# Summing the squared rows of the output projection on GpSimd instead of by a ones-matmul per tile on TensorE

A Trainium2 kernel in raw Bass, reviewed for correctness before it was run.

## The reference

~~~python
import math
import jax, jax.numpy as jnp
from jax import lax
import numpy as np
D_MODEL = 2048
BATCH = 1
SEQ = 256
DEPTH = 1
GRID_W = 64
CTX_LEN = 256
MIX_W = D_MODEL
GDN_W = MIX_W // 2
HYENA_W = MIX_W - GDN_W
GDN_HEADS = 8
GDN_HEAD_DIM = GDN_W // GDN_HEADS
GDN_CONV = 5
GDN_CHUNK = 64
HYENA_CONV = 3
HYENA_EMB = 33
HYENA_FILTER_W = 64
HYENA_DECAY_TARGET = 1e-2
HYENA_FAST_PCT = 0.3
HYENA_SLOW_PCT = 1.5
D_FF = ((8 * D_MODEL // 3 + 255) // 256) * 256
EPS = 1e-6
COL_K = 0
COL_V = COL_K + GDN_W
COL_Q = COL_V + GDN_W
COL_BETA = COL_Q + GDN_W
COL_Z = COL_BETA + 4 * GDN_HEADS
COL_HY = COL_Z + GDN_W
IN_COLS = COL_HY + 3 * HYENA_W
kernel_name = "hybrid_gdn_hyena_prefix_dit_block"
def _rmsnorm(x, g):
    xf = x.astype(jnp.float32)
    y = xf * lax.rsqrt(jnp.mean(xf * xf, axis=-1, keepdims=True) + EPS)
    return (y * g.astype(jnp.float32)).astype(x.dtype)
def _l2norm(x):
    xf = x.astype(jnp.float32)
    return xf * lax.rsqrt(jnp.sum(xf * xf, axis=-1, keepdims=True) + EPS)
def _dwconv(u, w):
    K = w.shape[0]
    pad = K // 2
    L = u.shape[1]
    up = jnp.pad(u, ((0, 0), (pad, pad), (0, 0)))
    out = up[:, 0:L] * w[0]
    for i in range(1, K):
        out = out + up[:, i:i + L] * w[i]
    return out
def _adaln(cvec, w_mod, b_mod):
    m = jax.nn.silu(cvec) @ w_mod + b_mod
    return jnp.split(m[..., None, :], 6, axis=-1)
def _heads(t):
    return t.reshape(t.shape[:-1] + (GDN_HEADS, GDN_HEAD_DIM))
def _gdn_gates(ba, a_log, dt_bias):
    ba = ba.astype(jnp.float32).reshape(ba.shape[:-1] + (2, 2, GDN_HEADS))
    beta = jax.nn.sigmoid(ba[..., 0, :, :])
    g = -jnp.exp(a_log.astype(jnp.float32)) * jax.nn.softplus(ba[..., 1, :, :] + dt_bias.astype(jnp.float32))
    return beta, g
def _to_chunks(t):
    B, L, H = t.shape[:3]
    t = t.reshape((B, L // GDN_CHUNK, GDN_CHUNK, H) + t.shape[3:])
    return jnp.moveaxis(t, (1, 3), (0, 2))
def _gdn_chunks(k, v, beta, g):
    kc, vc, bc, gc = _to_chunks(k), _to_chunks(v), _to_chunks(beta), _to_chunks(g)
    gcum = jnp.cumsum(gc, axis=-1)
    idx = jnp.arange(GDN_CHUNK)
    strict = idx[:, None] > idx[None, :]
    diff = jnp.where(strict, gcum[..., :, None] - gcum[..., None, :], 0.0)
    kk = jnp.einsum('nbhid,nbhjd->nbhij', kc, kc)
    a_strict = jnp.where(strict, bc[..., :, None] * kk * jnp.exp(diff), 0.0)
    lower_unit = a_strict + jnp.eye(GDN_CHUNK, dtype=a_strict.dtype)
    rhs = jnp.concatenate([vc * bc[..., None], kc * (bc * jnp.exp(gcum))[..., None]], axis=-1)
    sol = lax.linalg.triangular_solve(lower_unit, rhs, left_side=True, lower=True, unit_diagonal=True)
    dv = vc.shape[-1]
    return kc, gcum, sol[..., :dv], sol[..., dv:]
def _gdn_scan(kc, gcum, u, w, s0, emit):
    def step(s, xs):
        k_n, g_n, u_n, w_n = xs
        v_new = u_n - jnp.einsum('bhcd,bhde->bhce', w_n, s)
        g_last = g_n[..., -1]
        s_next = s * jnp.exp(g_last)[..., None, None] + jnp.einsum(
            'bhcd,bhce->bhde', k_n * jnp.exp(g_last[..., None] - g_n)[..., None], v_new)
        return s_next, ((s, v_new) if emit else None)
    return lax.scan(step, s0, (kc, gcum, u, w))
def _gdn_direction(q, k, v, beta, g, s0):
    kc, gcum, u, w = _gdn_chunks(k, v, beta, g)
    s_fin, (s_start, v_new) = _gdn_scan(kc, gcum, u, w, s0, True)
    qc = _to_chunks(q)
    idx = jnp.arange(GDN_CHUNK)
    incl = idx[:, None] >= idx[None, :]
    diff = jnp.where(incl, gcum[..., :, None] - gcum[..., None, :], 0.0)
    attn = jnp.where(incl, jnp.einsum('nbhid,nbhjd->nbhij', qc, kc) * jnp.exp(diff), 0.0)
    o = (jnp.einsum('nbhcd,nbhde->nbhce', qc * jnp.exp(gcum)[..., None], s_start)
         + jnp.einsum('nbhij,nbhje->nbhie', attn, v_new))
    N, B, H, C, E = o.shape
    return jnp.moveaxis(o, (0, 2), (1, 3)).reshape(B, N * C, H, E), s_fin
def _gdn_final_state(k, v, beta, g, s0):
    kc, gcum, u, w = _gdn_chunks(k, v, beta, g)
    s_fin, _ = _gdn_scan(kc, gcum, u, w, s0, False)
    return s_fin
def _hyena_filter(L, w1, b1, f1, w2, b2, f2, w3, b3, f3, w4):
    f32 = jnp.float32
    t = jnp.arange(L, dtype=f32)
    t01 = t / max(L - 1, 1)
    bands = (HYENA_EMB - 1) // 2
    freqs = jnp.linspace(1e-4, bands - 1, bands, dtype=f32)
    ang = (2.0 * math.pi / L) * t[:, None] * freqs[None, :]
    z = jnp.concatenate([t01[:, None], jnp.cos(ang), -jnp.sin(ang)], axis=-1)
    h = jnp.sin(f1.astype(f32) * (z @ w1.astype(f32) + b1.astype(f32)))
    h = jnp.sin(f2.astype(f32) * (h @ w2.astype(f32) + b2.astype(f32)))
    h = jnp.sin(f3.astype(f32) * (h @ w3.astype(f32) + b3.astype(f32)))
    h = h @ w4.astype(f32)
    max_decay = math.log(HYENA_DECAY_TARGET) / HYENA_FAST_PCT
    min_decay = math.log(HYENA_DECAY_TARGET) / HYENA_SLOW_PCT
    deltas = jnp.abs(jnp.linspace(min_decay, max_decay, HYENA_W, dtype=f32))
    window = jnp.exp(-t01[:, None] * deltas[None, :])
    return h * jnp.tile(window, (1, 2))
def _long_conv_bidir(u, filt):
    L, C = u.shape[1], u.shape[2]
    hf, hb = filt[:, :C], filt[:, C:]
    taps = jnp.concatenate([hf, jnp.zeros((1, C), filt.dtype), hb[:0:-1]], axis=0)
    U = jnp.fft.rfft(u.astype(jnp.float32), n=2 * L, axis=1)
    K = jnp.fft.rfft(taps, n=2 * L, axis=0)
    y = jnp.fft.irfft(U * K[None], n=2 * L, axis=1)[:, :L]
    return y.astype(u.dtype)
def _mixer(h, s0_f, s0_b, p):
    B, L, _ = h.shape
    proj = h @ p['w_in']
    qkv = jax.nn.silu(_dwconv(proj[..., COL_K:COL_BETA], p['conv_qkv']))
    k = _l2norm(_heads(qkv[..., COL_K:COL_V]))
    v = _heads(qkv[..., COL_V:COL_Q]).astype(jnp.float32)
    q = _l2norm(_heads(qkv[..., COL_Q:COL_BETA])) * (GDN_HEAD_DIM ** -0.5)
    beta, g = _gdn_gates(proj[..., COL_BETA:COL_Z], p['a_log'], p['dt_bias'])
    o_f, s_f = _gdn_direction(q, k, v, beta[:, :, 0], g[:, :, 0], s0_f)
    o_b, s_b = _gdn_direction(jnp.flip(q, 1), jnp.flip(k, 1), jnp.flip(v, 1),
                              jnp.flip(beta[:, :, 1], 1), jnp.flip(g[:, :, 1], 1), s0_b)
    z = jax.nn.silu(_heads(proj[..., COL_Z:COL_HY]).astype(jnp.float32))
    o = _rmsnorm(o_f + jnp.flip(o_b, 1), p['gdn_norm']) * z
    o = o.reshape(B, L, GDN_W).astype(h.dtype)
    hy = _dwconv(proj[..., COL_HY:], p['conv_hy']) + p['conv_hy_b']
    x0, x1, vh = jnp.split(hy, 3, axis=-1)
    uh = x1 * vh
    filt = _hyena_filter(L, p['filt_w1'], p['filt_b1'], p['filt_freq1'], p['filt_w2'], p['filt_b2'],
                         p['filt_freq2'], p['filt_w3'], p['filt_b3'], p['filt_freq3'], p['filt_w4'])
    y = x0 * (_long_conv_bidir(uh, filt) + p['hyena_bias'] * uh)
    out = jnp.concatenate([o, y], axis=-1) @ p['w_out']
    return out, s_f, s_b
def _block(s, mod, s0_f, s0_b, p):
    sh_a, sc_a, g_a, sh_f, sc_f, g_f = mod
    h = _rmsnorm(s, p['norm_pre_mix']) * (1.0 + sc_a) + sh_a
    out, s_f, s_b = _mixer(h, s0_f, s0_b, p)
    s = s + g_a * _rmsnorm(out, p['norm_post_mix'])
    h = _rmsnorm(s, p['norm_pre_ffn']) * (1.0 + sc_f) + sh_f
    ff = (jax.nn.silu(h @ p['w_gate']) * (h @ p['w_up'])) @ p['w_down']
    s = s + g_f * _rmsnorm(ff, p['norm_post_ffn'])
    return s, s_f, s_b
def _context_states(ctx, mod, p):
    sh_a, sc_a = mod[0], mod[1]
    h = _rmsnorm(ctx, p['norm_pre_mix']) * (1.0 + sc_a) + sh_a
    kv = jax.nn.silu(_dwconv(h @ p['w_in'][:, COL_K:COL_Q], p['conv_qkv'][:, COL_K:COL_Q]))
    k = _l2norm(_heads(kv[..., :GDN_W]))
    v = _heads(kv[..., GDN_W:]).astype(jnp.float32)
    beta, g = _gdn_gates(h @ p['w_in'][:, COL_BETA:COL_Z], p['a_log'], p['dt_bias'])
    s0 = jnp.zeros((ctx.shape[0], GDN_HEADS, GDN_HEAD_DIM, GDN_HEAD_DIM), jnp.float32)
    s_f = _gdn_final_state(k, v, beta[:, :, 0], g[:, :, 0], s0)
    s_b = _gdn_final_state(jnp.flip(k, 1), jnp.flip(v, 1), jnp.flip(beta[:, :, 1], 1), jnp.flip(g[:, :, 1], 1), s0)
    return s_f, s_b
def setup_inputs(seed: int = 0) -> dict:
    key = jax.random.key(seed)
    ks = jax.random.split(key, 34)
    f32 = jnp.float32
    D, NL = D_MODEL, DEPTH
    def nrm(k, shape, scale):
        return jax.random.normal(k, shape, f32) * scale
    dt = jnp.exp(jax.random.uniform(ks[13], (NL, 2, GDN_HEADS), f32, math.log(1e-3), math.log(1e-1)))
    return {
        'x': nrm(ks[0], (BATCH, SEQ, D), 1.0),
        'c': nrm(ks[1], (BATCH, D), 1.0),
        'ctx': nrm(ks[2], (BATCH, CTX_LEN, D), 1.0),
        'c_ctx': nrm(ks[3], (D,), 1.0),
        'w_mod': nrm(ks[4], (NL, D, 6 * D), 0.5 * D ** -0.5),
        'b_mod': nrm(ks[5], (NL, 6 * D), 0.02),
        'norm_pre_mix': 1.0 + nrm(ks[6], (NL, D), 0.05),
        'norm_post_mix': 1.0 + nrm(ks[7], (NL, D), 0.05),
        'norm_pre_ffn': 1.0 + nrm(ks[8], (NL, D), 0.05),
        'norm_post_ffn': 1.0 + nrm(ks[9], (NL, D), 0.05),
        'w_in': nrm(ks[10], (NL, D, IN_COLS), D ** -0.5),
        'conv_qkv': nrm(ks[11], (NL, GDN_CONV, 3 * GDN_W), GDN_CONV ** -0.5),
        'a_log': jnp.log(jax.random.uniform(ks[12], (NL, 2, GDN_HEADS), f32, 1.0, 16.0)),
        'dt_bias': dt + jnp.log(-jnp.expm1(-dt)),
        'gdn_norm': 1.0 + nrm(ks[14], (NL, GDN_HEAD_DIM), 0.05),
        'conv_hy': nrm(ks[15], (NL, HYENA_CONV, 3 * HYENA_W), HYENA_CONV ** -0.5),
        'conv_hy_b': nrm(ks[16], (NL, 3 * HYENA_W), 0.02),
        'filt_w1': nrm(ks[17], (NL, HYENA_EMB, HYENA_FILTER_W), HYENA_EMB ** -0.5),
        'filt_b1': nrm(ks[18], (NL, HYENA_FILTER_W), 0.02),
        'filt_freq1': 1.0 + nrm(ks[19], (NL, HYENA_FILTER_W), 0.05),
        'filt_w2': nrm(ks[20], (NL, HYENA_FILTER_W, HYENA_FILTER_W), HYENA_FILTER_W ** -0.5),
        'filt_b2': nrm(ks[21], (NL, HYENA_FILTER_W), 0.02),
        'filt_freq2': 1.0 + nrm(ks[22], (NL, HYENA_FILTER_W), 0.05),
        'filt_w3': nrm(ks[23], (NL, HYENA_FILTER_W, HYENA_FILTER_W), HYENA_FILTER_W ** -0.5),
        'filt_b3': nrm(ks[24], (NL, HYENA_FILTER_W), 0.02),
        'filt_freq3': 1.0 + nrm(ks[25], (NL, HYENA_FILTER_W), 0.05),
        'filt_w4': nrm(ks[26], (NL, HYENA_FILTER_W, 2 * HYENA_W), 0.02),
        'hyena_bias': nrm(ks[27], (NL, HYENA_W), 1.0),
        'w_out': nrm(ks[28], (NL, MIX_W, D), MIX_W ** -0.5),
        'w_gate': nrm(ks[29], (NL, D, D_FF), D ** -0.5),
        'w_up': nrm(ks[30], (NL, D, D_FF), D ** -0.5),
        'w_down': nrm(ks[31], (NL, D_FF, D), D_FF ** -0.5),
    }
def reference(x, c, ctx, c_ctx, w_mod, b_mod, norm_pre_mix, norm_post_mix, norm_pre_ffn, norm_post_ffn,
              w_in, conv_qkv, a_log, dt_bias, gdn_norm, conv_hy, conv_hy_b,
              filt_w1, filt_b1, filt_freq1, filt_w2, filt_b2, filt_freq2, filt_w3, filt_b3, filt_freq3, filt_w4,
              hyena_bias, w_out, w_gate, w_up, w_down):
    for layer in range(DEPTH):
        p = {
            'norm_pre_mix': norm_pre_mix[layer], 'norm_post_mix': norm_post_mix[layer],
            'norm_pre_ffn': norm_pre_ffn[layer], 'norm_post_ffn': norm_post_ffn[layer],
            'w_in': w_in[layer], 'conv_qkv': conv_qkv[layer], 'a_log': a_log[layer], 'dt_bias': dt_bias[layer],
            'gdn_norm': gdn_norm[layer], 'conv_hy': conv_hy[layer], 'conv_hy_b': conv_hy_b[layer],
            'filt_w1': filt_w1[layer], 'filt_b1': filt_b1[layer], 'filt_freq1': filt_freq1[layer],
            'filt_w2': filt_w2[layer], 'filt_b2': filt_b2[layer], 'filt_freq2': filt_freq2[layer],
            'filt_w3': filt_w3[layer], 'filt_b3': filt_b3[layer], 'filt_freq3': filt_freq3[layer],
            'filt_w4': filt_w4[layer], 'hyena_bias': hyena_bias[layer], 'w_out': w_out[layer],
            'w_gate': w_gate[layer], 'w_up': w_up[layer], 'w_down': w_down[layer],
        }
        mod_x = _adaln(c, w_mod[layer], b_mod[layer])
        mod_c = _adaln(c_ctx[None], w_mod[layer], b_mod[layer])
        if layer + 1 < DEPTH:
            s0 = jnp.zeros((ctx.shape[0], GDN_HEADS, GDN_HEAD_DIM, GDN_HEAD_DIM), jnp.float32)
            ctx, s_f, s_b = _block(ctx, mod_c, s0, s0, p)
        else:
            s_f, s_b = _context_states(ctx, mod_c, p)
        x, _, _ = _block(x, mod_x, s_f, s_b, p)
    return x
_drawn_inputs = setup_inputs
def setup_inputs(seed=0):
    import zlib
    import numpy as np
    out = dict(_drawn_inputs(seed))
    spreads = {}
    factors = {'ctx': 4.404,
     'c_ctx': 7.879,
     'norm_post_mix': 3.475,
     'norm_pre_ffn': 2.855,
     'norm_post_ffn': 3.787,
     'gdn_norm': 8.0,
     'conv_hy_b': 5.956,
     'filt_b1': 8.0,
     'filt_freq1': 8.0,
     'filt_b2': 8.0,
     'filt_freq2': 8.0,
     'filt_b3': 8.0,
     'filt_freq3': 8.0}
    for name, (base, spread) in spreads.items():
        noise = np.random.default_rng([zlib.crc32(name.encode()), seed]).standard_normal(out[name].shape)
        drawn = base * np.exp(spread * noise) if base else spread * noise
        out[name] = __import__('jax').numpy.asarray(drawn.astype(out[name].dtype))
    for name, factor in factors.items():
        out[name] = (out[name] * factor).astype(out[name].dtype)
    return out
~~~

## The kernel before

This version passed the check below.

Parts that the change does not touch are left out, as marked.

~~~python
from contextlib import ExitStack
import numpy as np
import concourse.bass as bass
from concourse import mybir
F32 = mybir.dt.float32
F32R = mybir.dt.float32r
BF16 = mybir.dt.bfloat16
I32 = mybir.dt.int32
ALU = mybir.AluOpType
ACT = mybir.ActivationFunctionType
P = 128
D = 2048
KT_N = D // P
SEQ = 256
TOK = 512
CH = 128
NCHUNK = TOK // CH
HEADS = 8
HD = 128
HY_CH = 1024
FF = 5632
FF_T = FF // P
EPS = 1e-6
KW, HW_ = 5, 3
EMB = 33
FW = 64
PI_IN = float(np.nextafter(np.float32(np.pi), np.float32(0)))
TWO_PI = (6.28125, float(np.float32(round((2 * np.pi - 6.28125) * 2 ** 20) / 2 ** 20)))
TWO_PI += (2 * np.pi - sum(TWO_PI),)
TILE = 2048
ORDER = ((2, 3, 0, 1), (3, 2, 1, 0))
LEVELS = (1, 2, 4, 8, 16, 32, 64)
RAW_SLOTS, SPLIT_SLOTS = 3, 2
RAW_OF_4 = [0, 1, 2, 1]
class Phase:
    def __init__(self, name, n, iters, raw=None, split=None, joined=False):
        self.name, self.n, self.iters, self.joined = name, n, iters, joined
        self.raw = raw or [j % RAW_SLOTS for j in range(n)]
        self.split = split or [j % SPLIT_SLOTS for j in range(n)]
class Stream:
# ... lines 41 to 54 left out
    def free(self, slots, p, i, j):
        if isinstance(i, int):
            g = self.gap(slots, self.tile(p, i, j))
        else:
            g = min(self.gap(slots, self.tile(p, n, j)) for n in range(p.iters))
        return None if g is None else self.tile(p, i, j) - g + 1
# ... lines 61 to 68 left out
    def refill(self, p, i, j):
        if isinstance(i, int):
            t = self.tile(p, i, j)
            return [self.at(u) for u in range(t + 1, min(t + 4, self.total)) if self.release[u] == t]
        found = None
        for n in range(p.iters if p.joined else p.iters - 1):
            t = self.tile(p, n, j)
# ... lines 76 to 88 left out
def host_constants():
# ... lines 90 to 99 left out
    C, S = np.cos(t * w), np.sin(t * w)
# ... lines 101 to 114 left out
def build(nc, A, out):
    ctx = ExitStack()
    with ctx:
        base0 = (nc.sbuf_base + 63) // 64 * 64
        KB = 1024
        def at(name, kb, shape, dt=F32):
            return nc.alloc_sbuf_tensor_at(name, shape, dt, offset=base0 + int(kb * KB))
        def sem(name):
            return ctx.enter_context(nc.semaphore(name))
# ... lines 124 to 183 left out
        MOD_SLOT = [0, 1, 2, 3, 4, 5, 0, 1, 2, 3] + [4, 5, 6, 0, 1] * 3 + [7, 5, 6, 8, 7, 5, 6]
# ... lines 185 to 191 left out
        filt = at("filt", 8, [P, 2, 2 * HY_CH])
        dft_f = at("dft_front", 24, [P, 2, 2, SEQ])
        fm = at("filter_mlp", 28, [FW, 4, SEQ])
        hb0 = at("hy_bias", 36, [1, HY_CH])
        fw = at("filter_w", 40, [FW, 3 * FW + 2 * HY_CH])
        ab = at("taps_sum_diff", 48, [P, 2, 2, HY_CH])
        kri_f = [at(f"k_re_im_front{part}", kb, [P, 2, 4, SEQ]) for part, kb in enumerate((132, 148))]
        win = at("window", 80, [P, 2, HY_CH])
        fv = at("filter_v", 207.0625, [FW, 8])
        kri = at("k_re_im", 32, [P, KT_N, TOK])[:, :, SEQ:]
        dft = at("dft", 80, [P, 4, 2, SEQ])
        pp = [[at(f"prod{part}{f}", kb, [P, HY_CH]) for f, kb in enumerate(kbs)]
              for part, kbs in enumerate(((162.0625, 166.0625), (170.0625, 179.0625)))]
        hyt = at("hy_products", 175.0625, [P, 2, 2, SEQ])
        mh = at("mix_hi", 0, [P, KT_N, SEQ], F32R)
        ml = at("mix_lo", 16, [P, KT_N, SEQ], F32R)
        xres = at("x_res", 32, [P, KT_N, SEQ])
        ot = at("proj_out", 48, [P, KT_N, SEQ])
        r2 = at("rms2", 164, [P, 3, SEQ])
        osq = at("o_sq", 167, [P, 2, SEQ])
        xsq2 = at("x_res_sq", 140, [P, 8, SEQ])
        h2f = at("h2_unshifted", 170, [P, KT_N, SEQ])
        h2 = at("h2_hi_lo", 0, [P, KT_N, 2, SEQ], F32R)
        h2h, h2l = h2[:, :, 0], h2[:, :, 1]
        fhi = at("ff_hi", 131.75, [P, FF_T, SEQ], F32R)
        flo = (at("ff_lo_a", 48, [P, 12, SEQ], F32R), at("ff_lo_b", 175.75, [P, 32, SEQ], F32R))
        fs = at("ff_silu", 60, [P, 2, SEQ])
        fa = at("ff_act", 62, [P, 2, SEQ])
        gs = at("ff_gate", 120, [P, 2, SEQ])
        uh = at("ff_up", 122, [P, 2, SEQ])
        scal2 = at("scales2", 131, [P, 3, KT_N])
        dn = at("down_out", 0, [P, 2, D])
        dsq = at("down_sq", 16, [P, 2, 512])
        r3 = at("rms3", 21, [P, 4, 2])
        dss = at("down_sumsq", 21.0625, [P, 4, 2])
        rdiag = at("rms_diagonal", 20, [P, 2, P])
        res = at("result", 48, [P, KT_N, SEQ])
        G = [ctx.enter_context(nc.psum_tensor(f"g{i}", [P, 512], F32)) for i in range(6)]
        O = [ctx.enter_context(nc.psum_tensor(f"o{i}", [P, 512], F32)) for i in range(2)]
        GA = Phase("gates", 1, 1, [2], [1])
        H0, Hf = Phase("head0", 3, 1, [0, 1, 0]), Phase("heads_first", 6, 1, [1, 0] * 3, [1, 0] * 3)
        H = Phase("heads", 12, 3, [1, 0] * 6, [1, 0] * 6, joined=True)
        HT = Phase("heads_tail", 11, 1, [1, 0] * 5 + [1], [1, 0] * 5 + [1])
# ... lines 235 to 237 left out
        DN = Phase("down", 24, 2, split=[1, 0] * 12)
        st = Stream([GA, H0, Hf, H, HT, W0, W, Fa0, Fa, Fb, DN])
        st.plan()
        N_CONST = 10
        in_order = lambda a, p, first: (A[a], [first + j for j in range(p.n)], p.n)
        of_heads = lambda h: [7 * (h + 1) + j for j in range(3)] + [7 * h + j for j in range(3, 6)]
        src = {"gates": in_order("w_gates_t", GA, 0), "head0": in_order("w_heads_t", H0, 0),
# ... lines 245 to 249 left out
        DNK, DN_PARTS = 11, (4, 4, 3)
        kri_d = nc.dram_tensor("k_re_im_spilled", (P, KT_N, SEQ), F32, kind="Internal").ap()
# ... lines 252 to 258 left out
        lev_ready = sem("lev_ready")
        mod_used, rows_out, rows_t, mod_cols = sem("mod_tile_used"), sem("mod_rows_out"), sem("mod_rows_t"), sem("mod_cols")
        mpiece_landed, mtile_landed, dpiece_landed = ([sem(f"mod_{n}_landed{s}") for s in range(c)]
                                                      for n, c in (("head", 3), ("out", 2), ("down", 4)))
        first_landed, first_used = sem("mod_first_landed"), sem("mod_first_used")
        mtile_done, macc_used = sem("mod_late_piece_done"), sem("mod_sum_used")
        scal_ready, hx_ready, h_hi, h_lo = sem("scales_ready"), sem("h_ctx_scaled"), sem("h_hi_ready"), sem("h_lo_ready")
        gates_act, gates_dve, gates_t = sem("gates_act"), sem("gates_dve"), sem("gates_pe")
        evac, taps_done, tanh_st, silu_done = sem("head_tile_out"), sem("conv_taps_done"), sem("conv_tanh"), sem("silu_done")
        z_tanh, zs_done, uh_t, uh_out = sem("z_tanh"), sem("z_silu_done"), sem("uh_transposed"), sem("uh_out")
        inv_pe, inv_act, inv_dve = sem("inverse_pe"), sem("inverse_act"), sem("inverse_dve")
        beta_rows, att_done = sem("beta_rows"), sem("attention_done")
        scan_pe, scan_act, scan_dve = ([sem(f"scan_{n}_{m}") for m in "fb"] for n in ("pe", "act", "dve"))
        o_pe, o_act, o_dve = sem("o_pe"), sem("o_act"), sem("o_dve")
        filt_in, filt_in2, fl_pe, fl_act, fl_dve = (sem("filter_mlp_in"), sem("filter_in"), sem("filter_pe"), sem("filter_act"),
                                                    sem("filter_dve"))
        kri_out, kri_in, dft_in = sem("k_re_im_stored"), sem("k_re_im_back"), sem("dft_back")
        hy_u, hy_p, hy_b, hy_y = sem("hyena_transformed"), sem("hyena_products"), sem("hyena_back"), sem("hyena_out")
        y_hi, y_lo, mix_hi, mix_lo = sem("hyena_hi"), sem("hyena_lo"), sem("mix_hi_ready"), sem("mix_lo_ready")
        wo_free, wo_sq, wo_sum, post1 = sem("out_bank_free"), sem("out_sq"), sem("out_sq_used"), sem("res_done")
        r_ln, r_exp, r_done, h2_s = sem("rms2_log_ready"), sem("rms2_first_ready"), sem("rms2_ready"), sem("h2_scaled")
        s2_sq, s2_sum, h2_f, h2_hi, h2_lo = sem("res_sq"), sem("res_sq_used"), sem("h2_f32"), sem("h2_hi"), sem("h2_lo")
        ff_half, ff_gate = sem("ff_half_out"), sem("ff_gate_summed")
        ff_silu, ff_act, ff_hi, ff_lo = sem("ff_silu"), sem("ff_act"), sem("ff_hi"), sem("ff_lo")
        dn_free, dn_sq, dn_y, dn_r = sem("down_banks_free"), sem("down_sq"), sem("down_last_out"), sem("down_rms_ready")
        dn_t, fin = sem("down_turned"), sem("result_ready")
        LV = range(1, 7)
        STEPS = {"ip": ["tok", "dec", "kT", "qT", "kk", "u"] + [x for l in LV for x in (f"Y{l}", f"UT{l}", f"U{l}") if x != "U6"],
                 "ia": ["lf", "vt", "sq", "e2", "e1", "qn", "kT", "qT", "qe"] + [f"Y{l}" for l in LV],
                 "iv": ["hv", "nr", "kt", "A", "U0", "ag"] + [x for l in LV for x in (f"M{l}", f"DT{l}", f"D{l}")] + ["Z"],
                 "sp": ["z0", "s0", "k1", "z1", "s1", "k2", "z2", "s2", "k3", "z3"],
                 "sa": ["vs0", "vs1", "vs2", "vn2", "vn3"],
                 "sv": ["v0", "S0", "w1", "S1", "w2", "S2", "w3"],
                 "op": ["o2", "o3", "tr"], "ov": ["o", "mix"]}
        def wait_step(e, s, kind, h, name):
            n = len(STEPS[kind]) * h + (STEPS[kind].index(name) + 1)
            if not (isinstance(n, int) and n <= 0):
                e.wait_ge(s, n)
        def wait_count(e, s, n):
            if not (isinstance(n, int) and n <= 0):
                e.wait_ge(s, n)
# ... lines 300 to 315 left out
        HEAD_TILES, TAIL_TILES = "kvqzxh", "zxh" + "y" * HEADS
        FIRST_OUT = (0, 1, 2, 3, 4, 5, 6, 8, 9, 10, 11, 12, 13, 14, 15, 7)
        def tile_number(p, i, j):
            return st.tile(p, i, j) - 1
        PAIR_USES, HEAD_PIECES = (11, 11, 10), 16 * (HEADS - 1)
# ... lines 321 to 336 left out
        IDN, TRI, ONES = sq[:, 0], (sq[:, 1], sq[:, 2]), sq[:, 3]
        hvv = [t[:].rearrange("p (t c d) -> p t c d", t=7, c=NCHUNK) for t in hv]
        BETA, HALF_BETA, EG, NEG_BETA_EG, E_REM, E_LAST, BETA_GAP = range(7)
        X, Y, Z, F, OO = G[0], G[1], G[2], (G[3], G[4]), G[5]
        BOTH = (0, 1)
# ... lines 342 to 348 left out
        def newton(e, y, x, t):
            e.tensor_scalar(y.bitcast(I32), x.bitcast(I32), -0.5, float(0x5F3759DF), ALU.mult, ALU.add)
            e.drain()
            for _ in range(3):
# ... lines 353 to 355 left out
        def newton_step(e, y, x, t):
# ... lines 357 to 359 left out
            e.drain()
            return e.scalar_tensor_tensor(out=y, in0=t, scalar=1.5, in1=y, op0=ALU.add, op1=ALU.mult)
        def split_hi(e, p, i, j):
            e.wait_ge(landed[p.raw[j]], st.landed(p, i, j))
            n = size(p, j)
            e.copy(whi[p.split[j]][:, :n], raw[p.raw[j]][:, :n]).then_inc(hi_ready, 1)
        def split_lo(e, p, i, j):
            e.wait_ge(hi_ready, st.tile(p, i, j) + 1)
# ... lines 368 to 370 left out
        def refill(e, split, p, i, j):
            e.wait_ge(w_used, st.tile(p, i, j) + 1)
            for u in st.refill(p, i, j):
                split(e, *u)
        def tile_done(e, p, i, j):
            e.wait_ge(w_used, st.tile(p, i, j) + 1)
        def tile_ready(e, p, i, j):
            e.wait_ge(hi_ready, st.tile(p, i, j) + 1)
            e.wait_ge(lo_ready, st.tile(p, i, j) + 1)
        def mm3(e, o, s, kk, xh, xl, first, last):
            a, b = whi[s][:, kk * P:(kk + 1) * P], wlo[s][:, kk * P:(kk + 1) * P]
            e.matmul(o, a, xh, start=first, stop=False)
            e.matmul(o, a, xl, start=False, stop=False)
            return e.matmul(o, b, xh, start=False, stop=last)
        def mm_pair(e, o, s, kk, xs, xh, first, last):
            a, b = whi[s][:, kk * P:(kk + 1) * P], wlo[s][:, kk * P:(kk + 1) * P]
            e.matmul(o[:, :], a, xs.rearrange("p q n -> p (q n)"), start=first, stop=False)
            return e.matmul(o[:, :SEQ], b, xh, start=False, stop=last)
        def mm_tokens(e, b, s, n, kk, xh, xl, first, last):
            o = b[:, :].rearrange("p (n c) -> p n c", n=4)
            wh, wl = (w[s][:, :4 * P * n].rearrange("p (n k c) -> p k n c", n=4, k=n)[:, kk] for w in (whi, wlo))
            e.matmul(o, xh, wh, start=first, stop=False)
            e.matmul(o, xh, wl, start=False, stop=False)
            return e.matmul(o, xl, wh, start=False, stop=last)
        DN_BANKS = ((O[0], O[1]), (G[2], G[3]))
        TURN_BANKS = (O[0], O[1], G[0], G[1], G[5], G[4], G[2], G[3])
        DN_GROUP = lambda i, j: (2 * i + j // 12, j % 12)
        block = ctx.enter_context(nc.Block())
        def column_sums(pe, n, sums, bank, b0, b1):
            pe.wait_ge(mtile_done, n)
            for b in range(b0, b1):
                last = pe.matmul(bank[:, SEQ + b:SEQ + b + 1], sums[b // 4][:, b % 4 * P:(b % 4 + 1) * P], ONES[:, 0:1],
                                 start=True, stop=True)
            return last
        def mod_column_sum(pe, n, sums, bank):
            column_sums(pe, n, sums, bank, 0, 4 * len(sums)).then_inc(macc_used, 1)
        def inverse_pe(pe, h, u, step):
            n = int(step[-1]) if step[-1].isdigit() else 0
            if step == "tok":
# ... lines 410 to 418 left out
                for c in range(2):
                    pe.matmul(Z[:, at_chunk(2 + c)], strict[:, 0], bM[:, c], start=True, stop=False)
                    last = pe.matmul(Z[:, at_chunk(2 + c)], strict[:, 1], bD[:, c], start=False, stop=True)
            elif step == "dec":
                w_ia(pe, h, "vt")
                for c in range(NCHUNK):
                    pe.matmul(Y[:, at_chunk(c)], bM[:, c], strict[:, 0], start=True, stop=False)
                    last = pe.matmul(Y[:, at_chunk(c)], bD[:, c], strict[:, 1], start=False, stop=True)
            elif step == "kT":
                w_iv(pe, h, "kt")
# ... lines 429 to 436 left out
            elif step == "kk":
                w_ia(pe, h, "qT")
                for c in range(NCHUNK):
                    pe.matmul(X[:, at_chunk(c)], kT[u][:, c], kT[u][:, c], start=True, stop=True)
                for c in range(2):
                    last = pe.matmul(Y[:, at_chunk(c)], kT[u][:, c], qT[:, c], start=True, stop=True)
            elif step == "u":
                w_iv(pe, h, "U0")
                w_ia(pe, h, "qe")
                for c in range(NCHUNK):
                    pe.matmul(X[:, at_chunk(c)], bY[:, c], IDN, start=(c == 0), stop=True, skip_group_check=True)
                for c in range(NCHUNK):
                    last = pe.matmul(Z[:, at_chunk(c)], IDN, bY[:, c], start=(c == 0), stop=True, skip_group_check=True)
            elif step[0] == "Y":
                if n == 1:
# ... lines 452 to 454 left out
                for c in range(NCHUNK):
                    last = pe.matmul(Y[:, at_chunk(c)], bM[:, c], bDT[:, c], start=True, stop=True)
            elif step[:2] == "UT":
                w_ia(pe, h, f"Y{n}")
                w_iv(pe, h, f"D{n}")
                for c in range(NCHUNK):
                    last = pe.matmul(X[:, at_chunk(c)], bD[:, c], bY[:, c], start=False, stop=True, skip_group_check=True)
            else:
                for c in range(NCHUNK):
                    last = pe.matmul(Z[:, at_chunk(c)], bY[:, c], bD[:, c], start=False, stop=True, skip_group_check=True)
            last.then_inc(inv_pe, 1)
        def scan_pe_(pe, h, u, step):
# ... lines 467 to 473 left out
            if step[0] == "o":
# ... lines 475 to 479 left out
                for d in BOTH:
                    c = ORDER[d][n]
                    pe.matmul(OO[:, at_chunk(c)], qe[u][:, 2 * d + c], bS[d][:, n % 2], start=(n == 2 and d == 0), stop=True,
                              skip_group_check=True)
                    last = pe.matmul(OO[:, at_chunk(c)], att[d][:, c], vt[d][:, 1], start=False, stop=True, skip_group_check=True)
                last.then_inc(o_pe, 1)
                return
            if step == "z0":
                w_ov(pe, h - 1, "mix")
            for d in BOTH:
                c = ORDER[d][n]
                if step[0] == "z":
                    w_sv(pe, d, h, f"w{n}" if n else "v0")
                    last = pe.matmul(F[d][:, at_chunk(0)], bZ[d][:, c], vt[d][:, 0], start=True, stop=True)
                elif step[0] == "k":
                    w_sv(pe, d, h, f"S{n - 1}")
                    last = pe.matmul(F[d][:, at_chunk(1)], kT[u][:, c], bS[d][:, n % 2], start=True, stop=True)
                else:
                    w_sa(pe, d, h, f"vn{n}" if n == 2 else f"vs{n}")
                    last = pe.matmul(F[d][:, at_chunk(2)], ktok[u][:, c], vs[d][:], start=True, stop=True)
                last.then_inc(scan_pe[d], 1)
        def uh_pe(pe, h, taps):
# ... lines 502 to 516 left out
        def filter_mlp_pe(pe, l):
# ... lines 518 to 521 left out
            w, x = (fw[:, l * FW:(l + 1) * FW], fm[:, 0]) if l else (fw[0:EMB, 0:FW], fm[0:EMB, 3])
            pe.matmul(G[3][0:FW, 0:SEQ], w, x, start=True, stop=True).then_inc(fl_pe, 1)
        def filter_taps_pe(pe, s):
            t, n = s // 4, s % 4
# ... lines 526 to 530 left out
            pe.matmul(G[3 + s % 3][:, :], fm[:, 0, t * P:(t + 1) * P], fw[:, 3 * FW + n * 512:3 * FW + (n + 1) * 512],
                      start=True, stop=True).then_inc(fl_pe, 1)
        def filter_dft_pe(pe, q, t):
            part, f, n = q // 4, (q // 2) % 2, q % 2
# ... lines 535 to 581 left out
        def gates_pe(pe, slot):
# ... lines 583 to 587 left out
            elif slot == 3:
                pe.wait_ge(gates_dve, 3)
                for d in range(2):
                    pe.matmul(G[1][:, d * 32:(d + 1) * 32], TRI[d], gt[:, :, 8 * d:8 * d + 8], start=True, stop=True)
                pe.matmul(G[2][:, 0:64], ONES, gt[:, :, :], start=True, stop=True).then_inc(gates_t, 1)
        def head_pe(pe, p, i, j0, g, u):
            def pr(n):
# ... lines 595 to 646 left out
        def _(pe):
# ... lines 648 to 662 left out
            def rows_to_columns(m):
# ... lines 664 to 666 left out
                for b in range(4):
                    last = pe.matmul(G[1][:, b * 2:(b + 1) * 2], rows[:, b * P:(b + 1) * P], sel[:], start=True, stop=True)
                last.then_inc(rows_t, 1)
            def gates_part(k0, k1):
# ... lines 671 to 676 left out
            def squares(j):
                pe.wait_ge(xsq_done, j + 1)
                for kk in range(4):
                    last = pe.matmul(G[0][32 * kk:32 * kk + 32, :], ONES[:, 0:32], xsq[:, kk], start=(j == 0), stop=(j == 3))
                last.then_inc(xsq_used, 1)
            def squares_sum():
                pe.wait_ge(xsum_rows, 1)
                pe.matmul(G[2][:, :], ONES, rr[:, 2], start=True, stop=True).then_inc(xsum_done, 1)
            def mlp(l):
                filter_mlp_pe(pe, l)
# ... lines 687 to 716 left out
            first_chunk(1)
            head_piece(pe, H0, 0, 2, "q", 0, 8)
            first_chunk(2)
            head_piece(pe, H0, 0, 2, "q", 8, KT_N)
            first_chunk(3)
            pe.wait_ge(rows_out, 9)
            for b in range(4):
                last = pe.matmul(G[4][:, b * 2:(b + 1) * 2], rows[:, b * P:(b + 1) * P], sel[:], start=True, stop=True)
            last.then_inc(rows_t, 1)
            head_pe(pe, Hf, 0, 0, 0, 0)
            for i in range(H.iters):
                head_pe(pe, H, i, 0, 2 * i + 1, 1)
                head_pe(pe, H, i, 6, 2 * i + 2, 0)
            tail_pe(pe)
            def out_tile(j):
                tile_ready(pe, W, 0, j)
                pe.wait_ge(wo_free, j + 3)
                for k in range(KT_N):
                    last = mm3(pe, O[j % 2][:, :SEQ], W.split[j], k, mh[:, k], ml[:, k], k == 0, k == KT_N - 1)
                last.then_inc(w_used, 1)
                sum_squares(j + 1, (j + 1) % 2, False)
            def sum_squares(m, u, first, last=False):
                pe.wait_ge(wo_sq, m + 1)
                pe.matmul(G[0][:, :SEQ], ONES, osq[:, u], start=first, stop=last).then_inc(wo_sum, 1)
            def keep_warm(n):
                for _ in range(n):
                    pe.matmul(G[5][:, 0:P], ONES, IDN, start=True, stop=True)
            sum_squares(0, 0, True)
            for j in range(W.n):
                out_tile(j)
            sums = [macc_o[:, n] for n in range(4)]
            keep_warm(2)
            sum_squares(KT_N - 1, 1, False, True)
            column_sums(pe, HEAD_PIECES + 16, sums, G[2], 0, 8)
            keep_warm(18)
            column_sums(pe, HEAD_PIECES + 32, sums, G[2], 8, 16).then_inc(macc_used, 1)
            keep_warm(12)
            pe.wait_ge(post1, 1)
            keep_warm(4)
            for k in range(KT_N):
                pe.wait_ge(s2_sq, k // 4 + 1 if k < 12 else k - 8)
                pe.matmul(G[3][:, :SEQ], ONES, xsq2[:, k % 8], start=(k == 0), stop=(k == KT_N - 1)).then_inc(s2_sum, 1)
                if k in (3, 7):
                    keep_warm(3)
            keep_warm(8)
            pe.wait_ge(r_done, 2)
            keep_warm(6)
            def ff_tiles(p, i, m0, j0=0):
                for j in range(j0, 4):
                    tile_ready(pe, p, i, j)
                    b = (O[0], O[1], G[2], G[3])[j]
                    pe.wait_ge(ff_act, m0 + 2 * i + j // 2 + 1)
                    for k in range(KT_N):
# ... lines 770 to 806 left out
            for m, b in enumerate(TURN_BANKS):
                for k in (2 * m, 2 * m + 1):
                    for t in range(2):
                        last = pe.matmul(b[:, (k % 2) * SEQ + t * P:(k % 2) * SEQ + (t + 1) * P], dn[:, t, k * P:(k + 1) * P],
                                         rdiag[:, t], start=True, stop=True)
                last.then_inc(dn_t, 1)
        def inverse_act(act, h, u, step):
# ... lines 814 to 885 left out
        def _(act):
# ... lines 887 to 1000 left out
            def head_act(p, i, j0, g, u):
                def re(t):
                    refill(act, split_hi, p, i, j0 + t)
                def rp():
                    if not (isinstance(g, int) and g == 0):
                        act.wait_ge(w_used, st.tile(p, i, j0))
# ... lines 1007 to 1039 left out
            def tail_act():
# ... lines 1041 to 1076 left out
                act.wait_ge(w_used, st.tile(HT, 0, 0))
                split_hi(act, HT, 0, 1)
                inv("lf"); scan("vs0"); inv("be"); inv("vt"); scan("vs1"); uhc(); inv("sq"); inv("e2"); re(0); scan("vs2")
                inv("e1"); inv("qn"); inv("kT"); inv("qT"); inv("qe"); ev(0); re(1); scan("vn3"); scan("os"); ev(1)
                inv("Y1"); re(2); inv("Y2"); ev(2); inv("Y3"); re(3); inv("Y4"); tz(); ev(3); inv("Y5"); re(4); inv("Y6")
                uhc2(); scan2("vs0"); ev(4); re(5); scan2("vs1"); ev(5); re(6); ev(6); scan2("vs2"); re(7); ev(7); re(8)
                scan2("vn3"); ev(8); scan2("os"); ev(9); re(9); yh(0); yh(1); mh_(0, 7); ev(10); re(10); mh_(7, 8); yh(2)
                yh(3)
            first_act()
            head_act(Hf, 0, 0, 0, 0)
            act.wait_ge(kri_out, 32)
            for i in range(H.iters):
                head_act(H, i, 0, 2 * i + 1, 1)
                head_act(H, i, 6, 2 * i + 2, 0)
            tail_act()
            act.sem_inc(wo_free, 2)
            def out_act(p, j, m):
                refill(act, split_hi, p, 0, j)
                act.copy(ot[:, m], O[j % 2][:, :SEQ])
                if m >= 2:
                    act.wait_ge(wo_sum, m - 1)
                act.activation(osq[:, j % 2], O[j % 2][:, :SEQ], ACT.Square).then_inc(wo_sq, 1)
                act.sem_inc(wo_free, 1)
            def root_guess(summed, sums):
                act.wait_ge(summed, KT_N)
                act.activation(r2[:, 0], sums[:, :SEQ], ACT.Ln, bias=small[:, 9:10], scale=1.0 / D).then_inc(r_ln, 1)
                act.drain()
                act.activation(r2[:, 0], r2[:, 0], ACT.Exp, scale=-0.5).then_inc(r_exp, 1)
            def out_last(j):
                m = KT_N - 2 + j
                tile_done(act, W, 0, W.n - 2 + j)
                act.wait_ge(wo_sum, m - 1)
                act.activation(osq[:, j], O[j][:, :SEQ], ACT.Square).then_inc(wo_sq, 1)
                act.copy(ot[:, m], O[j][:, :SEQ])
                act.sem_inc(wo_free, 1)
                if j == 1:
                    root_guess(wo_sum, G[0])
                refill(act, split_hi, W, 0, W.n - 2 + j)
                if j == 1:
                    act.wait_ge(r_done, 1)
                    act.activation(r2[:, 2, 0:1], ONES[:, 0:1], ACT.Ln)
            def res_squares(k0, k1):
                act.wait_ge(post1, k1)
                if k1 > 8:
                    act.wait_ge(s2_sum, k1 - 8)
                act.activation(xsq2[:, k0 % 8:(k1 - 1) % 8 + 1], xres[:, k0:k1], ACT.Square).then_inc(s2_sq, 1)
            def h2_scaled(k0, k1):
                for k in range(k0, k1):
                    last = act.activation(h2f[:, k], xres[:, k], ACT.Copy, scale=scal2[:, 1, k:k + 1])
                last.then_inc(h2_s, 1)
            for j in range(2):
                out_act(W0, j, j)
            for j in range(W.n - 2):
                out_act(W, j, j + 2)
            act.activation(r2[:, 0, 0:1], ONES[:, 0:1], ACT.Ln)
            out_last(0)
            out_last(1)
            act.sem_inc(ff_act, 2)
            res_squares(0, 4)
            res_squares(4, 8)
            h2_scaled(0, 4)
            res_squares(8, 12)
            h2_scaled(4, 8)
            for k in range(12, 16):
                res_squares(k, k + 1)
            root_guess(s2_sum, G[3])
            h2_scaled(8, 12)
            h2_scaled(12, 16)
            for k in range(KT_N):
                act.wait_ge(h2_f, k + 1)
                act.activation(h2h[:, k], h2f[:, k], ACT.Identity, bias=modc[:, 0, 48 + k:49 + k]).then_inc(h2_hi, 1)
            act.activation(fs[:, 0, 0:1], ONES[:, 0:1], ACT.Silu)
            def ff_act_(p, i, m0):
                for u in range(2):
                    m = m0 + 2 * i + u
                    gate, up = ((O[0], O[1]), (G[2], G[3]))[u]
                    tile_done(act, p, i, 2 * u)
                    act.copy(gs[:, u], gate[:, SEQ:]).then_inc(ff_half, 1)
                    refill(act, split_hi, p, i, 2 * u)
                    act.wait_ge(ff_gate, m + 1)
                    act.activation(fs[:, u], gs[:, u], ACT.Silu).then_inc(ff_silu, 1)
                    tile_done(act, p, i, 2 * u + 1)
                    act.copy(uh[:, u], up[:, SEQ:]).then_inc(ff_half, 1)
                    refill(act, split_hi, p, i, 2 * u + 1)
                    act.wait_ge(ff_act, m + 3)
                    act.copy(fhi[:, bass.ds(m, 1), :], fa[:, u:u + 1]).then_inc(ff_hi, 1)
# ... lines 1163 to 1167 left out
            for i in range(DN.iters):
                for j in range(DN.n):
                    n, q = DN_GROUP(i, j)
                    refill(act, split_hi, DN, i, j)
                    if q == 11:
# ... lines 1173 to 1179 left out
                        if n < 3:
                            last.then_inc(dn_free, 1)
        mulv, addv, subv = ALU.mult, ALU.add, ALU.subtract
        def conv(e, dst, pre, taps_of, n):
            w = dst.shape[-1]
# ... lines 1185 to 1350 left out
        def _(v):
# ... lines 1352 to 1426 left out
            def conv_qkv(p, i, j, t, taps_):
                v.wait_ge(evac, tile_number(p, i, j) + 1)
                n = silu[t].shape[1]
                conv(v, silu[t][:], pre[:, 0:n], lambda q: taps_[:, 5 * t + q:5 * t + q + 1], KW).then_inc(taps_done, 1)
            def conv_hy(p, i, j, dst, tap, first=None):
                v.wait_ge(evac, tile_number(p, i, j) + 1)
                last = conv(v, dst, pre[:, 0, 1:3 + SEQ], tap, HW_)
                if first is not None:
                    v.drain()
                    last = v.tensor_tensor(first, first, dst, mulv)
                last.then_inc(taps_done, 1)
            def conv_silu(h, t):
# ... lines 1439 to 1478 left out
            def head_dve(p, i, j0, g, u):
                def re(t):
                    refill(v, split_lo, p, i, j0 + t)
                def rp():
                    if not (isinstance(g, int) and g == 0):
                        v.wait_ge(w_used, st.tile(p, i, j0))
# ... lines 1485 to 1520 left out
            def tail_dve():
# ... lines 1522 to 1564 left out
                v.wait_ge(w_used, st.tile(HT, 0, 0))
# ... lines 1566 to 1589 left out
            def split_half(s):
                p, i, j = third_ff
                v.wait_ge(hi_ready, st.tile(p, i, j) + 1)
                half = slice(s * TILE // 2, (s + 1) * TILE // 2)
                return v.tensor_tensor(wlo[p.split[j]][:, half], raw[p.raw[j]][:, half],
                                       whi[p.split[j]][:, half].bitcast(F32), subv)
            def row_rms(sums, n, meanwhile=None):
                v.wait_ge(r_ln, n)
                v.tensor_scalar(r2[:, 1], sums[:, :SEQ], 1.0 / D, EPS, mulv, addv)
                if meanwhile:
                    meanwhile()
# ... lines 1601 to 1682 left out
            v.wait_ge(dn_sq, 8)
            v.scalar_tensor_tensor(out=r3[:, 1], in0=dss[:, 3], scalar=1.0 / D, in1=r3[:, 3], op0=mulv, op1=addv)
            v.drain()
            newton(v, r3[:, 0], r3[:, 1], r3[:, 2])
            for t in range(2):
                v.tensor_scalar(rdiag[:, t], IDN, r3[:, 0, t:t + 1], None, mulv).then_inc(dn_r, 1)
            for m, b in enumerate(TURN_BANKS):
                v.wait_ge(dn_t, m + 1)
                for k in (2 * m, 2 * m + 1):
                    v.scalar_tensor_tensor(out=res[:, k], in0=b[:, (k % 2) * SEQ:(k % 2 + 1) * SEQ], scalar=scal2[:, 2, k:k + 1],
                                           in1=xres[:, k], op0=mulv, op1=addv).then_inc(fin, 1)
        @block.gpsimd
        def _(g):
            def piece(n, k):
                return A["w_mod_t"][4 * n + k // 4][:, k % 4 * 512:(k % 4 + 1) * 512]
            def head_load(h, u):
                for k in range(16):
                    wait_count(g, mtile_done, 16 * h + k + 1 - piece_gap(u, k))
                    s = piece_slot(u, k)
                    g.dma_start(mpiece_h[s][:], piece(13 + h, k)).then_inc(mpiece_landed[s], 16)
            g.dma_start(fw[0:EMB, 0:FW], A["filt_w1"]).then_inc(filt_in, 16)
            g.dma_start(fm[0:EMB, 3], A["c_pos"]).then_inc(filt_in, 16)
            g.dma_start(fv[:], A["filt_v"]).then_inc(filt_in, 16)
            g.dma_start(fw[:, FW:2 * FW], A["filt_w2"]).then_inc(filt_in, 16)
            g.dma_start(fw[:, 2 * FW:3 * FW], A["filt_w3"]).then_inc(filt_in, 16)
            g.dma_start(vec[:], A["norms_t"]).then_inc(consts_in, 16)
            g.dma_start(bmod[:], A["b_mod_t"]).then_inc(consts_in, 16)
            g.dma_start(levf[:], A["c_lev"]).then_inc(consts_in, 16)
            g.dma_start(taps[:], A["conv_qkv_t"]).then_inc(consts_in, 16)
            g.dma_start(hytaps[:], A["conv_hy_t"]).then_inc(consts_in, 16)
            g.dma_start(hybias[:], A["conv_hy_b_t"]).then_inc(consts_in, 16)
            g.dma_start(small[32:48, 0:1], A["a_log_t"]).then_inc(consts_in, 16)
            g.dma_start(small[32:48, 1:2], A["dt_bias_t"]).then_inc(consts_in, 16)
            g.dma_start(small[:, 2:3], A["gdn_norm_t"]).then_inc(consts_in, 16)
            g.dma_start(small[:, 3:4], A["gdn_norm_t"]).then_inc(consts_in, 16)
            g.wait_ge(lo_ready, 1)
            g.wait_ge(mod_used, 32)
            for j in range(4):
                if j:
                    g.wait_ge(first_used, j)
                g.dma_start(mraw_h[:], A["w_mod_t"][48 + j]).then_inc(first_landed, 16)
            g.wait_ge(first_used, 4)
            head_load(0, 0)
            with g.Fori(0, H.iters) as i:
                head_load(2 * i + 1, 1)
                head_load(2 * i + 2, 0)
            w_ov(g, HEADS - 1, "mix")
            by_pairs = A["w_mod_t"].rearrange("(c g) p (h f) -> g h p c f", g=4, h=2)
            for t in range(16):
                if t >= 2:
                    g.wait_ge(mtile_done, HEAD_PIECES + 2 * (t - 1))
                c, k = 8 + 2 * (t // 8), t % 8
                g.dma_start(mtile_o[t % 2][:].rearrange("p (c f) -> p c f", c=2), by_pairs[k // 2, k % 2][:, c:c + 2])\
                    .then_inc(mtile_landed[t % 2], 16)
            tile_done(g, Fb, Fb.iters - 1, Fb.n - 1)
            with g.Fori(0, 4) as i:
                for k in range(16):
                    wait_count(g, mtile_done, HEAD_PIECES + 32 + 16 * i + k - 3)
                    g.dma_start(mpiece_d[k % 4][:], piece(20 + i, k)).then_inc(dpiece_landed[k % 4], 16)
        @block.sync
        def _(sp):
            def load(p, i, j):
                n = st.free(st.raw, p, i, j)
                if n is not None:
                    sp.wait_ge(lo_ready, n)
                if p is DN:
                    (n, q), m = DN_GROUP(i, j), P * DN_PARTS[j % 3]
                    rows_ = A["w_down_t"].rearrange("(g n b) p f -> g b p n f", n=4, b=4)[n, q // 3]
                    sp.dma_start(raw[p.raw[j]][:, :4 * m].rearrange("p (n f) -> p n f", n=4),
                                 rows_[:, :, 4 * P * (q % 3):4 * P * (q % 3) + m]).then_inc(landed[p.raw[j]], 16)
                    return
                a, first, step = src[p.name]
                sp.dma_start(raw[p.raw[j]][:], a[step * i + first[j]]).then_inc(landed[p.raw[j]], 16)
            def stream(p):
                if p.iters <= 2:
# ... lines 1758 to 1862 left out
def kernel(**inputs):
    import concourse.bacc as bacc
    from concourse.bass_utils import run_bass_kernel_spmd
    arrays = layouts(inputs)
    nc = bacc.Bacc("TRN2", target_bir_lowering=False, num_devices=1)
    aps = {n: nc.dram_tensor(f"in_{n}", a.shape, mybir.dt.from_np(a.dtype), kind="ExternalInput").ap()
           for n, a in arrays.items()}
    out = nc.dram_tensor("out_0", (KT_N, P, SEQ), F32, kind="ExternalOutput").ap()
# ... lines 1871 to 1875 left out
~~~

## The change

The post-mix RMS norm needs the sum over 16 output tiles of their squares. Before, TensorE added each tile's squares into G[0] with a ones-matmul between projection tiles, which made it wait for ScalarE after every tile. Now GpSimd adds the squares of tiles 0 to 14 into a new SBUF buffer, `osum`, between its late modulation loads. TensorE then needs only two ones-matmuls at the end, one over `osum` and one over the last tile's squares, and signals them through `wo_rows`.

~~~diff
--- before.py
+++ after.py
@@ -208,8 +208,9 @@
         xres = at("x_res", 32, [P, KT_N, SEQ])
         ot = at("proj_out", 48, [P, KT_N, SEQ])
         r2 = at("rms2", 164, [P, 3, SEQ])
         osq = at("o_sq", 167, [P, 2, SEQ])
+        osum = at("o_sq_sum", 169, [P, SEQ])
         xsq2 = at("x_res_sq", 140, [P, 8, SEQ])
         h2f = at("h2_unshifted", 170, [P, KT_N, SEQ])
         h2 = at("h2_hi_lo", 0, [P, KT_N, 2, SEQ], F32R)
         h2h, h2l = h2[:, :, 0], h2[:, :, 1]
@@ -275,8 +276,9 @@
         kri_out, kri_in, dft_in = sem("k_re_im_stored"), sem("k_re_im_back"), sem("dft_back")
         hy_u, hy_p, hy_b, hy_y = sem("hyena_transformed"), sem("hyena_products"), sem("hyena_back"), sem("hyena_out")
         y_hi, y_lo, mix_hi, mix_lo = sem("hyena_hi"), sem("hyena_lo"), sem("mix_hi_ready"), sem("mix_lo_ready")
         wo_free, wo_sq, wo_sum, post1 = sem("out_bank_free"), sem("out_sq"), sem("out_sq_used"), sem("res_done")
+        wo_rows = sem("out_sq_rows")
         r_ln, r_exp, r_done, h2_s = sem("rms2_log_ready"), sem("rms2_first_ready"), sem("rms2_ready"), sem("h2_scaled")
         s2_sq, s2_sum, h2_f, h2_hi, h2_lo = sem("res_sq"), sem("res_sq_used"), sem("h2_f32"), sem("h2_hi"), sem("h2_lo")
         ff_half, ff_gate = sem("ff_half_out"), sem("ff_gate_summed")
         ff_silu, ff_act, ff_hi, ff_lo = sem("ff_silu"), sem("ff_act"), sem("ff_hi"), sem("ff_lo")
@@ -733,21 +735,21 @@
                 pe.wait_ge(wo_free, j + 3)
                 for k in range(KT_N):
                     last = mm3(pe, O[j % 2][:, :SEQ], W.split[j], k, mh[:, k], ml[:, k], k == 0, k == KT_N - 1)
                 last.then_inc(w_used, 1)
-                sum_squares(j + 1, (j + 1) % 2, False)
-            def sum_squares(m, u, first, last=False):
-                pe.wait_ge(wo_sq, m + 1)
-                pe.matmul(G[0][:, :SEQ], ONES, osq[:, u], start=first, stop=last).then_inc(wo_sum, 1)
+            def sum_squares():
+                pe.wait_ge(wo_sum, KT_N - 1)
+                pe.matmul(G[0][:, :SEQ], ONES, osum[:], start=True, stop=False)
+                pe.wait_ge(wo_sq, KT_N)
+                pe.matmul(G[0][:, :SEQ], ONES, osq[:, 1], start=False, stop=True).then_inc(wo_rows, 1)
             def keep_warm(n):
                 for _ in range(n):
                     pe.matmul(G[5][:, 0:P], ONES, IDN, start=True, stop=True)
-            sum_squares(0, 0, True)
             for j in range(W.n):
                 out_tile(j)
             sums = [macc_o[:, n] for n in range(4)]
             keep_warm(2)
-            sum_squares(KT_N - 1, 1, False, True)
+            sum_squares()
             column_sums(pe, HEAD_PIECES + 16, sums, G[2], 0, 8)
             keep_warm(18)
             column_sums(pe, HEAD_PIECES + 32, sums, G[2], 8, 16).then_inc(macc_used, 1)
             keep_warm(12)
@@ -1096,10 +1098,10 @@
                 if m >= 2:
                     act.wait_ge(wo_sum, m - 1)
                 act.activation(osq[:, j % 2], O[j % 2][:, :SEQ], ACT.Square).then_inc(wo_sq, 1)
                 act.sem_inc(wo_free, 1)
-            def root_guess(summed, sums):
-                act.wait_ge(summed, KT_N)
+            def root_guess(summed, n, sums):
+                act.wait_ge(summed, n)
                 act.activation(r2[:, 0], sums[:, :SEQ], ACT.Ln, bias=small[:, 9:10], scale=1.0 / D).then_inc(r_ln, 1)
                 act.drain()
                 act.activation(r2[:, 0], r2[:, 0], ACT.Exp, scale=-0.5).then_inc(r_exp, 1)
             def out_last(j):
@@ -1109,9 +1111,9 @@
                 act.activation(osq[:, j], O[j][:, :SEQ], ACT.Square).then_inc(wo_sq, 1)
                 act.copy(ot[:, m], O[j][:, :SEQ])
                 act.sem_inc(wo_free, 1)
                 if j == 1:
-                    root_guess(wo_sum, G[0])
+                    root_guess(wo_rows, 1, G[0])
                 refill(act, split_hi, W, 0, W.n - 2 + j)
                 if j == 1:
                     act.wait_ge(r_done, 1)
                     act.activation(r2[:, 2, 0:1], ONES[:, 0:1], ACT.Ln)
@@ -1138,9 +1140,9 @@
             res_squares(8, 12)
             h2_scaled(4, 8)
             for k in range(12, 16):
                 res_squares(k, k + 1)
-            root_guess(s2_sum, G[3])
+            root_guess(s2_sum, KT_N, G[3])
             h2_scaled(8, 12)
             h2_scaled(12, 16)
             for k in range(KT_N):
                 act.wait_ge(h2_f, k + 1)
@@ -1699,8 +1701,16 @@
                 for k in range(16):
                     wait_count(g, mtile_done, 16 * h + k + 1 - piece_gap(u, k))
                     s = piece_slot(u, k)
                     g.dma_start(mpiece_h[s][:], piece(13 + h, k)).then_inc(mpiece_landed[s], 16)
+            def add_squares(m):
+                g.wait_ge(wo_sq, m + 1)
+                if m == 0:
+                    last = g.tensor_copy(osum[:], osq[:, 0])
+                else:
+                    g.drain()
+                    last = g.tensor_tensor(osum[:], osum[:], osq[:, m % 2], ALU.add)
+                last.then_inc(wo_sum, 1)
             g.dma_start(fw[0:EMB, 0:FW], A["filt_w1"]).then_inc(filt_in, 16)
             g.dma_start(fm[0:EMB, 3], A["c_pos"]).then_inc(filt_in, 16)
             g.dma_start(fv[:], A["filt_v"]).then_inc(filt_in, 16)
             g.dma_start(fw[:, FW:2 * FW], A["filt_w2"]).then_inc(filt_in, 16)
@@ -1733,8 +1743,12 @@
                     g.wait_ge(mtile_done, HEAD_PIECES + 2 * (t - 1))
                 c, k = 8 + 2 * (t // 8), t % 8
                 g.dma_start(mtile_o[t % 2][:].rearrange("p (c f) -> p c f", c=2), by_pairs[k // 2, k % 2][:, c:c + 2])\
                     .then_inc(mtile_landed[t % 2], 16)
+                if t >= 3:
+                    add_squares(t - 3)
+            add_squares(KT_N - 3)
+            add_squares(KT_N - 2)
             tile_done(g, Fb, Fb.iters - 1, Fb.n - 1)
             with g.Fori(0, 4) as i:
                 for k in range(16):
                     wait_count(g, mtile_done, HEAD_PIECES + 32 + 16 * i + k - 3)
~~~

## The check

The check is the build for the chip, then a run in the instruction-level simulator with its race detector on. The run must end, and the outputs must be finite and agree with the reference within bounds. The ways it can end:

A. it passes
B. a data race: two accesses to the same memory (SBUF, PSUM or DRAM) that nothing orders, a PSUM bank conflict among them
C. a semaphore race: a wait that different increments can meet, or an increment or clear that is not ordered with a wait and can change what the wait sees
D. deadlock or hang: instructions wait on each other for ever, whether the build finds the cycle, the simulator stops, or the run times out
E. NaN or inf turns up in an output or on the way
F. wrong values: finite, but they differ from the reference by more than the check allows
G. a read of memory that was never written or still holds another tile's data, or an access out of bounds
H. the build refuses the kernel: no space, an operand or instruction that the hardware rules do not allow, or a check of the builder such as low-precision accumulation
I. the chip stops the program with an error

## The review, before the run

**New buffer.** `osum` takes 169 to 170 KB, after `osq` (167 to 169) and before `h2f` (170).
- It lies almost wholly inside the old `prod01` (166.0625 to 170.0625), which `osq` already overlaps. GpSimd first writes it after `wo_sq >= 1`, so it inherits the ordering that protected `osq`.
- `fhi` covers it later, but ScalarE has waited on `wo_rows` by then.

**osq slots.**
- ScalarE writes slot m%2 after `act.wait_ge(wo_sum, m - 1)`. The (m-1)-th increment now comes from `add_squares(m-2)`, the slot's last reader.
- For m=14 and 15 the waits are 13 and 14, which is right.
- TensorE waits for 15 adds, then `wo_sq >= 16`, and reads slot 1, which holds m=15. GpSimd adds m=0..14, so `wo_sum` ends at 15 and no visible wait asks for 16.

**osum in place.** `g.drain()` stands before each add, and each core stays on its own partitions. The first write is a copy, so nothing unwritten is read.

**G[0].** The two matmuls use start=True/stop=False, then start=False/stop=True, with no other write to G[0] between. `root_guess(wo_rows, 1, G[0])` waits for the second. The second call keeps `s2_sum` at 16.

**Deadlock.**
- GpSimd's load t waits for `mtile_done` of pairs 0..t-2, then does add t-3. Square m needs add m-2, made at t=m+1, hence pairs 0..m-1.
- If VectorE handles pair t after output tile t+lag, a cycle needs lag of at least 3.
- The last adds need pairs 0..13 before the first row RMS. Two pieces per pair over 14 pairs gives 28.
- VectorE's loop is not shown, so some risk stays.

**O banks: the least trusted place.** Tile m+2 overwrites `O[m % 2]`, which ScalarE reads for tile m with `act.copy(ot[:, m], ...)` and the Square.
- In the old code, before `out_tile(j)` TensorE had already passed `pe.wait_ge(wo_sq, j + 1)`, through `sum_squares(0)` or the call ending `out_tile(j-1)`. That semaphore is attached to the Square of tile j, the last reader of the bank, so it was a true completion edge.
- The change deletes those waits from the tile loop. What is left is `pe.wait_ge(wo_free, j + 3)`, fed by a bare `act.sem_inc(wo_free, 1)` after the Square with no drain between.
- The Trainium skill's "PSUM — Partial Sum Buffer" page says semaphore ops run on the sequencer, which waits only until earlier instructions are dispatched. A trailing increment is not a completion signal; it belongs on the producing instruction or on a drain.

Worked with numbers: `sem_inc(wo_free, 2)` plus the one after tile 0 gives 3, and `out_tile(0)` starts matmuls into `O[0]`. Nothing says the Square of tile 0 has finished reading `O[0]`.

Other edges do not help.
- `tile_ready` waits for `hi_ready` of tile t+2. `refill` issues that split before the copy and Square of tile t.
- `lo_ready` follows `hi_ready` and does not involve the Square.
- `wo_sum` is waited on by TensorE only after the whole loop.

The other bare increment, `act.sem_inc(ff_act, 2)`, is backed by `r_done`. So the version that passed gives no evidence that a bare increment is accepted as a completion edge. The code's drains between dependent instructions of one engine suggest that in-flight work is tracked. The same page makes a TensorE write meeting a ScalarE read in one bank and quadrant an error.

In simulated time TensorE has a whole tile of matmuls between, so values would probably be right. The exposure is to the race detector. If the tool treats `sem_inc` as completing in order after the Square, the change is sound.

**Numerics and build.** Fp32 adds of 15 terms before the matmul only reorder the sum. GpSimd touches SBUF only. One more semaphore is harmless.

Chances: A 37%, B 44%, C 3%, D 9%, E 1%, F 2%, G 1%, H 2%, I 1%.
Forecast: B

## The result

The version failed with a data race.

~~~text
PsumBankConflict: PSUM bank conflict (core 0): PE WRITE(o0) and the earlier Activation READ(o0) both use PSUM bank 6, partitions 0-31, and nothing orders them: the earlier instruction is Activation instruction #694 and engine PE is only synchronized with Activation instructions through #692. Two engines may not access one 2048-byte PSUM bank within the same 32-partition quadrant at the same time, reads included and whether or not their bytes overlap (here partitions 0-127 on Activation and 0-127 on PE): the bank is one single-ported RAM per partition and the hardware does not arbitrate. On trn2 the NEFF runs to completion and NRT reports TRAINIUM_NC_ERROR_TYPE_PSUM_COLLISION (NRT_EXEC_COMPLETED_WITH_ERR, code 1004), a colliding read can return corrupted data and a colliding Activation or DVE write is mostly dropped; measured for every pairing of a PE write, an Activation read or write and a DVE read or write in one block, clean across quadrants and across banks. Order the two with a semaphore wait, or put them on different banks. (neuron-cc's scheduler fences such pairs, in a pass concourse does not run; Tile serializes the accesses to each PSUM bank.)
Prior Instruction I-9149 : ACT Activation out=[dt.float32@o_sq_175_set:[[512, 128], [1, 256]]] in=[dt.float32@o0_set:[[512, 128], [1, 256]], 0, 1, 0] func=ActivationFunctionType.Square  update:S[out_sq]++1
Current Instruction I-5332 :  PE Matmult wait:S[out_bank_free]>=3 out=[dt.float32@o0_set:[[512, 128], [1, 256]]] in=[dt.float32r@mix_hi_170_set:[[4096, 128], [1, 256]], dt.float32r@w_hi0_54_set:[[2048, 128], [1, 128]]] start_tensor_calc=True stop_tensor_calc=False tile_size=(128, 128) tile_position=(0, 0) 
~~~

## The repair

A later version passed the same check. Against the failing version:

~~~diff
--- before.py
+++ after.py
@@ -727,18 +727,19 @@
             last.then_inc(rows_t, 1)
             head_pe(pe, Hf, 0, 0, 0, 0)
             for i in range(H.iters):
                 head_pe(pe, H, i, 0, 2 * i + 1, 1)
                 head_pe(pe, H, i, 6, 2 * i + 2, 0)
             tail_pe(pe)
             def out_tile(j):
                 tile_ready(pe, W, 0, j)
                 pe.wait_ge(wo_free, j + 3)
+                pe.wait_ge(wo_sq, j + 1)
                 for k in range(KT_N):
                     last = mm3(pe, O[j % 2][:, :SEQ], W.split[j], k, mh[:, k], ml[:, k], k == 0, k == KT_N - 1)
                 last.then_inc(w_used, 1)
             def sum_squares():
                 pe.wait_ge(wo_sum, KT_N - 1)
                 pe.matmul(G[0][:, :SEQ], ONES, osum[:], start=True, stop=False)
                 pe.wait_ge(wo_sq, KT_N)
                 pe.matmul(G[0][:, :SEQ], ONES, osq[:, 1], start=False, stop=True).then_inc(wo_rows, 1)
             def keep_warm(n):
~~~

## Why

**The place.** The tool names two accesses to `o0`.
- The earlier is ScalarE's Square from `O[0]` into `osq`, with `update:S[out_sq]++1`. Its line is `act.activation(osq[:, j % 2], O[j % 2][:, :SEQ], ACT.Square).then_inc(wo_sq, 1)`.
- The later is a TensorE matmul with `wait:S[out_bank_free]>=3` and `start_tensor_calc=True`. In `out_tile` the wait is `pe.wait_ge(wo_free, j + 3)`, so 3 means j = 0. It is the first matmul of `out_tile(0)`, with k = 0, into `O[0]`.

**The arithmetic.** `act.sem_inc(wo_free, 2)` gives 2. After tile 0's copy and Square, `act.sem_inc(wo_free, 1)` gives 3, and the matmul may go. That last increment is an instruction of its own, not attached to the Square. The "PSUM — Partial Sum Buffer" page says that such an instruction runs on the sequencer, which waits only for earlier instructions to be dispatched. Value 3 therefore says that the Square was handed to ScalarE, not that it has finished reading.

The tool says the same in numbers. The Square is Activation instruction #694, and TensorE is synchronized only through #692. That fits an edge from `hi_ready`, which `refill` raises in a split issued before the copy and the Square. Which instruction #692 is, the message does not say.

**What the change took away.** Before, `sum_squares(0, 0, True)` ran ahead of the loop and waited for `wo_sq >= 1`. The call closing `out_tile(j)` was `sum_squares(j + 1, (j + 1) % 2, False)`, which waited for `wo_sq >= j + 2`. So before every `out_tile(j)` TensorE had waited for `wo_sq >= j + 1`. That count rises when the Square of tile j completes, and this Square is the last reader of `O[j % 2]`.

The wait was written to guard the read of `osq`, but it also guarded the O bank. Moving the summation to GpSimd removed both roles from the loop. The new `sum_squares` waits on `wo_sum` and `wo_sq` only after all W tiles. `wo_free` was left as the only edge about the bank, and it had never been sufficient alone.

**The repair.** One line in `out_tile`, `pe.wait_ge(wo_sq, j + 1)`, removes the fault. It restores the same threshold ahead of the same matmuls, on a semaphore that the Square itself raises. The copy into `ot` precedes the Square on ScalarE and carries no semaphore; the repaired version passes with the Square's edge standing for both.

This is a cure and not a silencing: TensorE now waits for the read to complete. It can add no new cycle, because `wo_free >= j + 3` already needed ScalarE to have passed the issue of that Square. The other lines of the repair's diff are context.

The rest of the change stays as it was: `osum`, `add_squares` on GpSimd, `wo_rows`, and the extra argument of `root_guess`. Since the repaired version passes with them, they needed no repair.

**Not settled.** The message reports one conflict. By the same reasoning, later tiles j lacked the edge too, but no run shows that. Attaching `wo_free`'s increment to a drain after the Square would also make it a completion edge; not run. Whether the change made the kernel faster is not shown.

## On a chip

Yes, it could: the Trainium skill's "PSUM — Partial Sum Buffer" page reports measured collisions between a TensorE write and a ScalarE read in one bank and quadrant, with status 1004 and wrong data for the colliding read. Damaged squares would spoil the sum used for the norm. Whether the two instructions would really overlap in time here is not shown.

## The review in hindsight

The forecast was right, and the review named the pair the tool reported: ScalarE's Square of tile 0 reading `O[0]` against the first matmuls of `out_tile(0)`.

The deciding step was to ask what else the deleted `pe.wait_ge(wo_sq, m + 1)` had been ordering besides `osq`. The review matched it to the last reader of `O[m % 2]` and saw that only the bare `act.sem_inc(wo_free, 1)` remained. It then ruled out `hi_ready`, `lo_ready` and `wo_sum` as substitutes.

It also checked that the passing version gave no evidence that a bare increment counts as completion, since in both uses it examined a real edge had stood beside it. The open question, whether the tool treats `sem_inc` as completing in order, is answered by the run: it does not.

One small slip has no bearing: `osum` (169 to 170) lies wholly, not "almost wholly", inside `prod01` (166.0625 to 170.0625).

## What to carry to other kernels

When a change moves work off an engine and deletes its waits, list every buffer and bank those waits ordered, not only the operand they were written for. For each one, find the edge that remains and check that its increment shows the last reader or writer complete, as one attached to it, to a later compute instruction of the same engine or to a drain after it does. A standalone semaphore increment after an instruction, with no drain or covering wait between them and not carried by a drain, shows dispatch, not completion, so it cannot release a PSUM bank by itself. That such an increment stood in a version that passed proves nothing if another wait covered the same pair.
